# A change to a kernel

A Trainium2 kernel in Tile. Each change is traced through the code before it is run; then its result is given, and at the end why.

## The inputs

From the reference program:

~~~python
D_MODEL = 1024
BATCH = 1
SEQ = 256
DEPTH = 2
N_A = DEPTH // 2
N_B = DEPTH - N_A
CONV_WIDTH = 31
N_HEADS = 8
HEAD_DIM = 64
V_DIM = 2 * HEAD_DIM
QK_WIDTH = 2 * N_HEADS * HEAD_DIM
V_WIDTH = N_HEADS * V_DIM
N_BUCKETS = 32
MAX_DISTANCE = 128
Q_BLOCK = 128
N_EXPERTS = 16
N_GROUPS = 4
EXPERTS_PER_GROUP = N_EXPERTS // N_GROUPS
TOP_K = 2
D_EXPERT = 512
ALPHA = (2.0 * DEPTH) ** 0.25
BETA = (8.0 * DEPTH) ** -0.25
LN_EPS = 1e-5
DEPTH_2 = 1
N_META = 16
SSD_HEAD_DIM = 64
SSD_INNER = D_MODEL
SSD_HEADS = SSD_INNER // SSD_HEAD_DIM
SSD_GROUPS = 2
SSD_STATE = 128
SSD_CONV = 4
CHUNK = 128
SB_HEAD_DIM = 64
SB_WIDTH = D_MODEL
SB_HEADS = SB_WIDTH // SB_HEAD_DIM
MIX_WIDTH = SSD_INNER + SB_WIDTH
D_FF = 256 * ((8 * D_MODEL // 3 + 255) // 256)
FFN_CONV = 3
EPS = 1e-6
XBC_WIDTH = SSD_INNER + 2 * SSD_GROUPS * SSD_STATE
OFF_Z = 0
OFF_XBC = OFF_Z + SSD_INNER
OFF_DT = OFF_XBC + XBC_WIDTH
OFF_Q = OFF_DT + SSD_HEADS
OFF_K = OFF_Q + SB_WIDTH
OFF_V = OFF_K + SB_WIDTH
def setup_inputs(seed=0):
    out = dict(first_inputs(seed))
    for name, value in second_inputs(seed + 1).items():
        if name != "x":
            out[name + "_2"] = value
    return out
def setup_inputs(seed=0):
    import zlib
    import numpy as np
    out = dict(_drawn_inputs(seed))
    spreads = {}
    factors = {'b_subln_g': 2.852, 'ssd_conv_b_2': 6.832, 'ffn_conv_b_2': 8.0}
    for name, (base, spread) in spreads.items():
        noise = np.random.default_rng([zlib.crc32(name.encode()), seed]).standard_normal(out[name].shape)
        drawn = base * np.exp(spread * noise) if base else spread * noise
        out[name] = __import__('jax').numpy.asarray(drawn.astype(out[name].dtype))
    for name, factor in factors.items():
        out[name] = (out[name] * factor).astype(out[name].dtype)
    return out
~~~

## The kernel

This version passes the check below. Parts that the changes do not touch are left out, as marked.

~~~python
import math
from contextlib import ExitStack
import ml_dtypes
import numpy as np
import concourse.bass as bass
import concourse.tile as tile
from concourse import mybir
F32 = mybir.dt.float32
FR = mybir.dt.float32r
BF16 = mybir.dt.bfloat16
I32 = mybir.dt.int32
AF = mybir.ActivationFunctionType
ALU = mybir.AluOpType
AX = mybir.AxisListType
P = 128
D = 1024
KT = D // P
T = 256
TB = T // P
# ... lines 20 to 24 left out
NE = 16
NG = 4
EG = 4
DE = 512
# ... lines 29 to 57 left out
NM = L - M0
# ... lines 59 to 79 left out
def shape_constants():
    i = np.arange(P)
    tie = np.where(np.arange(4)[None, :] < np.arange(4)[:, None], 0.0, np.finfo(np.float32).tiny)
    last = np.ones((P, 3))
    last[:112, 2] = 0.0
    return {
# ... lines 86 to 88 left out
        "e": {"tri": i[:, None] <= i[None, :], "mean": np.full((P, P), 1.0 / D), "ntri": -(i[:, None] >= i[None, :]).astype(np.float32),
              "ones": np.ones((P, P)), "nones": -np.ones((P, P)), "last": last},
# ... lines 91 to 205 left out
class Net:
    LAG = LAGS[0]
    def __init__(self, tc, I, out, dbg=None):
        self.tc = tc
        self.nc = tc.nc
        self.I = I
# ... lines 212 to 215 left out
        self.live = []
# ... lines 217 to 221 left out
        self.held = {}
# ... lines 223 to 228 left out
        self.held[name] = pool.tile(list(src.shape), BF16 if name[-1] == "b" else F32, name=name)
        dma(self.held[name], src)
    def col(self, name, j=0, n=1):
        g, at = COL_AT[name]
        return self.held[f"cols_{g}"][:, at + j:at + j + n]
    def cst(self, name):
        g, at, n = CST_AT[name]
        return self.held[f"cst_{g}"][:, at:at + n]
    def row(self, name, pool, tag, late=False):
        at, n = ROW_AT[name]
# ... lines 239 to 246 left out
    def pool(self, ctx, name, bufs, side="right", **k):
        return ctx.enter_context(self.tc.tile_pool(name=name, bufs=bufs, side=side, reuse_waits="tile", **k))
# ... lines 249 to 273 left out
        t = self.rings[ring].tile([P, 2, 1024], F32, tag="unit", name=f"u_{nm}_{i}")
# ... lines 275 to 282 left out
    def open_ring(self, ctx, ring, n):
        self.flush()
        self.rings[ring] = self.pool(ctx, ring, n, side="left")
        last = min(self.issued + n, len(self.plan))
        while self.issued < last:
# ... lines 288 to 301 left out
    def after(self, ins, prev):
        self.tc.add_manual_dep(ins.ins, prev.ins.name, mybir.DependencyInfo(mybir.DependencyClass.NoSync, mybir.DependencyReason.DATA), reason="order")
        return ins
    def expect(self, label, prev, engines=(mybir.EngineType.PE,)):
# ... lines 306 to 308 left out
        self.tc.add_manual_dep(hint, prev.ins.name, mybir.DependencyInfo(mybir.DependencyClass.NoSync, mybir.DependencyReason.DATA), reason="order")
# ... lines 310 to 318 left out
    def split_half(self, w, s, lo=None, pin=None):
# ... lines 320 to 324 left out
        if pin:
            self.after(c, pin)
# ... lines 327 to 334 left out
    def mm3(self, ps, lh, ll, rh, rl, first, last):
# ... lines 336 to 338 left out
        mm(ps, ll, rh, start=False, stop=last)
# ... lines 340 to 465 left out
    def inject(self, name):
        xs = [self.act.tile([P, D], F32, tag=f"xacc{tb}", name=f"inj_{name}{tb}") for tb in range(TB)]
# ... lines 468 to 473 left out
    def first_loads(self, between=lambda: None):
# ... lines 475 to 478 left out
        between()
# ... lines 480 to 509 left out
    def phase_a(self, late, early, c3):
# ... lines 511 to 536 left out
        def shifted(j):
            w = e2.tile([P, NC, QT], F32, tag="band", name=f"band{j}")
            c = self.col("w_dw", conv_pe.index(j) * NC, NC)
            self.after(nc.gpsimd.tensor_tensor(w, lanes, c.unsqueeze(2).to_broadcast([P, NC, QT]), ALU.mult), glu)
# ... lines 541 to 570 left out
        res = [self.act.tile([P, D], F32, tag=f"xacc{tb}", name=f"res{tb}") for tb in range(TB)]
        n = [self.act.tile([P, D], F32, tag=f"x{tb}", name=f"n{tb}") for tb in range(TB)]
        for j in range(KT):
# ... lines 574 to 586 left out
            if tap:
                self.after(glu, tap)
            for i in range(CONV_RUNS[j]):
                tap = next(taps)
                if i == 0:
                    self.after(tap, glu)
# ... lines 593 to 598 left out
        bp2 = self.row("b_pw2", self.yy, "yl", late=True)
# ... lines 600 to 608 left out
        self.normalize(halves, n, "a", AF.Silu)
# ... lines 610 to 614 left out
        def evac(j, pt):
            s = a2.tile([P, T], F32, tag="sil", name=f"sil{j}")
            nc.scalar.activation(s, pt, AF.Silu, bias=self.col("a_b", j), scale=self.col("a_g", j))
# ... lines 618 to 652 left out
    def mix_rows(self, l, late=True):
        return [self.row(f"mix_{c}{l}", self.yy, t, late) for c, t in (("g", "yh"), ("b", "yl"))]
    def moe(self, l, n, gname, bname, last_rings, rows):
        nc = self.nc
        with ExitStack() as ctx:
            b1 = self.pool(ctx, f"mb1_{l}", 1)
            b2 = self.pool(ctx, f"mb2_{l}", 2)
            self.LAG = LAGS[1]
            self.retire = {r: f"moe{l}" for r in last_rings}
            xacc = n
            xnh, xnl = [], []
            for tb in range(TB):
                xnh.append(self.act.tile([P, D], FR, tag=f"x{tb}", name=f"nh_{l}{tb}"))
                xnl.append(b1.tile([P, D], FR, tag=f"nl{tb}", name=f"nl_{l}{tb}"))
                nc.scalar.activation(xnh[tb], n[tb], AF.Copy)
            g_row, b_row = rows
            x1T = b1.tile([P, KT, T], F32, tag="xe", name=f"x1T{l}")
            def evac(j, pt):
                d = x1T[:, j]
                if j // 2 % 2 == 0:
                    nc.vector.tensor_scalar(d, pt, self.col(gname, j), self.col(bname, j), op0=ALU.mult, op1=ALU.add)
                else:
                    nc.scalar.activation(d, pt, AF.Identity, bias=self.col(bname, j), scale=self.col(gname, j))
            self.to_fm(n, evac, f"x1T{l}")
            lg = self.bank(f"lg{l}")
            for k in range(KT):
                r = slice(32 * (k % 4), 32 * (k % 4) + 32)
                nc.tensor.matmul(lg[r, :T], self.col("router_w", NE * k, 32), x1T[:, k], start=k < 4, stop=k >= 4)
            lgs = b1.tile([P, T], F32, tag="h", name=f"lgs{l}")
            nc.scalar.activation(lgs, lg[:, :T], AF.Copy)
            pa = self.bank(f"aff{l}")
            for tb in range(TB):
                nc.tensor.matmul(pa[:, tb * NE:(tb + 1) * NE], lgs[:, tb * P:(tb + 1) * P], self.col("groups", 0, NE), start=True, stop=True)
            aff = b1.tile([P, TB, NE], F32, name=f"affs{l}")
            nc.scalar.activation(aff, pa[:, :TB * NE].rearrange("p (t e) -> p t e", t=TB), AF.Sigmoid)
            self.warm(W["lg"])
            for tb in range(TB):
                self.tc.keep_in_program_order(nc.vector.tensor_tensor(xnl[tb], n[tb], xnh[tb].bitcast(F32), ALU.subtract))
            idg = b1.tile([P, TB, P + 2 * NE], FR, name=f"idg{l}")
            identr = idg[:, 0, :P]
            nc.gpsimd.tensor_copy(idg[:, :, :P], self.ident.unsqueeze(1).to_broadcast([P, TB, P]))
            posm, nmax, gates = self.route(l, b1, aff)
            gate_hl = idg[:, :, P:].rearrange("p t (e s) -> p t e s", s=2)
            nc.vector.tensor_copy(gate_hl[:, :, :, 0], gates)
            nc.vector.tensor_tensor(gate_hl[:, :, :, 1], gates, gate_hl[:, :, :, 0].bitcast(F32), ALU.subtract)
            sTs = b1.tile([P, 2, TB, P], FR, tag="sT", name=f"sT{l}")
            def select(g):
                st = b1.tile([P, TB, 4, CAP], FR, tag="S", name=f"S{l}{g}")
                for tb in range(TB):
                    nc.vector.tensor_tensor(st[:, tb], self.cst("iota").unsqueeze(1).to_broadcast([P, 4, CAP]),
                                            posm[:, tb, 4 * g:4 * g + 4].unsqueeze(2).to_broadcast([P, 4, CAP]), ALU.is_equal)
                return st
            def gather(g, st, steps=range(KT // 2), xe=None):
                if xe is None:
                    xe = b1.tile([P, KT, 2 * P], F32, tag="xe", name=f"xe{l}{g}")
                for i in steps:
                    px = self.bank(f"px{l}{g}{i}").rearrange("p (k s) -> p k s", k=2)
                    for k in range(2):
                        j = 2 * i + k
                        c = slice(j * P, (j + 1) * P)
                        for tb in range(TB):
                            sel = st[:, tb].rearrange("p e s -> p (e s)")
                            i0 = nc.tensor.matmul(px[:, k], xnh[tb][:, c], sel, start=tb == 0, stop=False)
                            if g:
                                self.after(i0, self.upped)
                            nc.tensor.matmul(px[:, k], xnl[tb][:, c], sel, start=False, stop=tb == TB - 1)
                        if k:
                            nc.scalar.activation(xe[:, j], px[:, k], AF.Identity, bias=self.col(bname, j), scale=self.col(gname, j))
                        else:
                            self.taken = nc.vector.tensor_scalar(xe[:, j], px[:, k], self.col(gname, j), self.col(bname, j), op0=ALU.mult, op1=ALU.add)
                return xe
            def slots(p, st):
                pt = self.bank(f"pst{l}{p}")[:, :TB * (P + 2 * NE)].rearrange("p (t s) -> p t s", t=TB)
                sT = sTs[:, p % 2]
                q = 2 * (p % 2)
                gc = b2.tile([P, 1], F32, tag="gc", name=f"gc{l}{p}")
                for tb in range(TB):
                    nc.tensor.matmul(pt[:, tb], st[:, tb, q:q + 2].rearrange("p e s -> p (e s)"), idg[:, tb], start=True, stop=True)
                nc.vector.tensor_copy(sT, pt[:, :, :P])
                for e in range(2):
                    r = slice(64 * e, 64 * e + 64)
                    at = P + 4 * p + 2 * e
                    nc.vector.tensor_reduce(gc[r], pt[r, :, at:at + 2], AX.XY, ALU.add)
                return sT, gc
            def col2(ps, a, b, ra, rb, first, last):
                nc.tensor.matmul(ps[0:64], a, ra, start=first, stop=last)
                self.upped = nc.tensor.matmul(ps[64:128], b, rb, start=first, stop=last)
            def both(i, k):
                return [w.rearrange("p (k n) -> p k n", k=k) for w in self.unit(f"moe{l}", i)]
            def up(p, q, xe, name):
                ps = self.bank(f"{name}{l}{p}")
                for h in range(2):
                    for s in range(2):
                        wa, wb = both(12 * p + 4 * q + 2 * h + s, 2)
                        for kk in range(2):
                            k = 4 * h + 2 * s + kk
                            o = P * (p % 2)
                            col2(ps, xe[:, k, o:o + 64], xe[:, k, o + 64:o + 128], wa[:, kk], wb[:, kk], k == 0, k == KT - 1)
                return ps
            def combine(yh, yl, sT, p, last=None, tbs=range(TB)):
                pin = (lambda ins: self.after(ins, self.upped)) if last and p < 7 or tbs == [0] else lambda ins: None
                for tb in tbs:
                    for nh in range(2):
                        pc = last[tb][nh] if last else self.bank(f"pc{l}{p}{tb}{nh}")
                        s = slice(nh * 512, nh * 512 + 512)
                        pin(nc.tensor.matmul(pc, sT[:, tb], yh[:, s], start=not last, stop=False))
                        pin(nc.tensor.matmul(pc, sT[:, tb], yl[:, s], start=False, stop=not last or p == 7))
                        if not last:
                            nc.vector.tensor_tensor(xacc[tb][:, s], pc, xacc[tb][:, s], ALU.add)
            st = select(0)
            self.preload(AF.Silu)
            xe = gather(0, st)
            for tb in range(TB):
                self.after(nc.vector.scalar_tensor_tensor(xacc[tb], n[tb], ALPHA, g_row, op0=ALU.mult, op1=ALU.mult), self.taken)
                nc.vector.scalar_tensor_tensor(xacc[tb], b_row, ALPHA, xacc[tb], op0=ALU.mult, op1=ALU.add)
            prev = sums = None
            def split(tb, high, low, eng):
                xh, xl = [self.act.tile([P, D], FR, tag=t, name=f"x{c}_{l}{tb}") for c, t in (("h", high), ("l", low))]
                nc.scalar.activation(xh, xacc[tb], AF.Copy)
                eng.tensor_tensor(xl, xacc[tb], xh.bitcast(F32), ALU.subtract)
                return xh, xl
            def residual(tb, xh, xl):
                for nh in range(2):
                    s = slice(nh * 512, (nh + 1) * 512)
                    nc.tensor.matmul(sums[tb][nh], identr, xh[:, s], start=True, stop=False)
                    nc.tensor.matmul(sums[tb][nh], identr, xl[:, s], start=False, stop=False)
            for p in range(8):
                if p == 7:
                    parts = split(0, "x0", "x1", nc.gpsimd)
                pg = up(p, 0, xe, "pg")
                if p == 7:
                    sums = [[self.bank(f"sum{l}{tb}{nh}") for nh in range(2)] for tb in range(TB)]
# ... lines 785 to 795 stand in the diff
                if p % 2 and p < 7:
                    st = select(p // 2 + 1)
                if p == 7:
                    self.preload("natural_log_exp_and_others")
                nc.vector.tensor_tensor(h, h, pu, ALU.mult)
                if p == 0:
                    sg = {0: slots(0, st)}
                elif p % 2 and p < 7:
                    xe = gather(p // 2 + 1, st, range(3 if p == 1 else 4))
                else:
                    combine(*prev, sums, [0])
                pt = self.bank(f"pht{l}{p}").rearrange("p (k s) -> p k s", k=4)
                for k in range(4):
                    nc.tensor.transpose(pt[:, k], h[:, k * P:(k + 1) * P], self.ident)
                hT = b1.tile([P, 4, P], F32, tag="h", name=f"hT{l}{p}")
                nc.scalar.activation(hT[:, 0:2], pt[:, 0:2], AF.Copy)
                nc.vector.tensor_copy(hT[:, 2:4], pt[:, 2:4])
                if p == 0:
                    sg[1] = slots(1, st)
                elif p == 1:
                    gather(1, st, range(3, 4), xe)
                if p > 1:
                    combine(*prev, sums, range(TB) if p % 2 and p < 7 else [1])
                if 0 < p < 7:
                    sg[p + 1] = slots(p + 1, st)
                sT, gc = sg.pop(p)
                py = [self.bank(f"py{l}{p}{nh}") for nh in range(2)]
                for hh in range(2):
                    for kk in range(2):
                        wa, wb = both(12 * p + 8 + 2 * hh + kk, 1)
                        k = 2 * hh + kk
                        for nh in range(2):
                            s = slice(nh * 512, nh * 512 + 512)
                            col2(py[nh], hT[:, k, 0:64], hT[:, k, 64:128], wa[:, 0, s], wb[:, 0, s], k == 0, k == 3)
                yh = self.yy.tile([P, D], FR, tag="yh", name=f"yh{l}{p}")
                yl = self.yy.tile([P, D], FR, tag="yl", name=f"yl{l}{p}")
                for nh in range(2):
                    s = slice(nh * 512, nh * 512 + 512)
                    nc.scalar.activation(yh[:, s], py[nh], AF.Copy, scale=gc)
                    nc.vector.scalar_tensor_tensor(yl[:, s], py[nh], gc, yh[:, s].bitcast(F32), op0=ALU.mult, op1=ALU.subtract)
                prev = (yh, yl, sT, p)
            combine(*prev, sums)
            if f"y{2 * l + 1}0" in self.dbg:
                for tb in range(TB):
                    t = self.act.tile([P, D], F32, tag=f"xacc{tb}", name=f"d_{l}{tb}")
                    for nh in range(2):
                        nc.vector.tensor_copy(t[:, nh * 512:(nh + 1) * 512], sums[tb][nh])
                    self.dump(f"y{2 * l + 1}{tb}", t)
        self.LAG = LAGS[0]
        return [self.act.tile([P, D], F32, tag=f"xacc{tb}", name=f"y_{l}{tb}") for tb in range(TB)], sums
    def rank(self, pool, v, n, name):
        nc = self.nc
        g = v.shape[1]
        vi = v.unsqueeze(2).to_broadcast([P, g, n, n])
        vj = v.unsqueeze(3).to_broadcast([P, g, n, n])
        tie = self.cst("tie").rearrange("p (j i) -> p j i", j=4)[:, :n, :n].unsqueeze(1).to_broadcast([P, g, n, n])
        d = pool.tile([P, g, n, n], F32, tag="h", name=f"rkd_{name}")
        nc.vector.tensor_tensor(d, vi, vj, ALU.subtract)
        nc.vector.tensor_tensor(d, d, tie, ALU.is_ge)
        rk = pool.tile([P, g, n], F32, tag=f"rk{g}", name=f"rk_{name}")
        nc.vector.tensor_reduce(rk, d, AX.X, ALU.add)
        return rk
    def route(self, l, b1, aff):
        nc = self.nc
        t1 = lambda name, shape, dt=F32, tag=None: b1.tile(shape, dt, tag=tag or name, name=f"{name}{l}")
        sel = t1("sel", [P, TB * NG, EG])
        nc.vector.tensor_tensor(sel.rearrange("p (t g) e -> p t (g e)", t=TB), aff, self.rbias.unsqueeze(1).to_broadcast([P, TB, NE]), ALU.add)
        rk = self.rank(b1, sel, EG, f"e{l}")
        top = t1("top", [P, TB * NG, EG])
        nc.vector.scalar_tensor_tensor(sel, rk, 1.5, sel, op0=ALU.is_lt, op1=ALU.mult)
        gs = t1("gs", [P, TB, NG])
        nc.vector.tensor_reduce(gs.rearrange("p t g -> p (t g)"), sel, AX.X, ALU.add)
        nc.vector.tensor_scalar(top, rk, 1.5, None, op0=ALU.is_lt)
        rg = self.rank(b1, gs, NG, f"g{l}")
        mask = t1("mask", [P, TB, NE], tag="sel")
        maskb = t1("maskb", [P, TB, NE], BF16)
        for m in (maskb, mask):
            nc.vector.scalar_tensor_tensor(m.rearrange("p t (g e) -> p (t g) e", g=NG), rg.rearrange("p t g -> p (t g)").unsqueeze(2).to_broadcast([P, TB * NG, EG]),
                                           0.5, top, op0=ALU.is_lt, op1=ALU.mult)
        pp = self.bank(f"pos{l}")
        nc.tensor.matmul(pp[:, 0:16], self.cst("before"), maskb[:, 0], start=True, stop=True)
        nc.tensor.matmul(pp[:, 16:32], self.cst("ones_b"), maskb[:, 0], start=True, stop=False)
        nc.tensor.matmul(pp[:, 16:32], self.cst("before"), maskb[:, 1], start=False, stop=True)
        nc.tensor.matmul(pp[:, 32:48], self.cst("ones_b"), maskb[:, 0], start=True, stop=False)
        nc.tensor.matmul(pp[:, 32:48], self.cst("ones_b"), maskb[:, 1], start=False, stop=True)
        nmf = t1("nmf", [P, 1])
        nc.vector.tensor_reduce(nmf, pp[:, 32:48], AX.X, ALU.max)
        nmax = t1("nmax", [P, 1], I32)
        nc.vector.tensor_copy(nmax, nmf)
        posm = t1("posm", [P, TB, NE])
        nc.vector.scalar_tensor_tensor(posm, pp[:, 0:32].rearrange("p (t e) -> p t e", t=TB), 1.0, mask, op0=ALU.add, op1=ALU.mult)
        self.warm(W["pos"][l])
        gates = t1("gates", [P, TB, NE])
        nc.vector.tensor_tensor(gates, aff, mask, ALU.mult)
        gsum = t1("gsum", [P, TB])
        nc.vector.tensor_reduce(gsum, gates, AX.X, ALU.add)
        nc.vector.reciprocal(gsum, gsum)
        nc.vector.tensor_tensor(gates, gates, gsum.unsqueeze(2).to_broadcast([P, TB, NE]), ALU.mult)
        return posm, nmax, gates
    def overflow(self, l, b1, xnh, xnl, identr, gname, bname, posm, gates, nmax, xacc):
        nc, tc = self.nc, self.tc
# ... lines 897 to 903 stand in the diff
        with tc.If(count > CAP, label=f"over{l}"):
            gov = b1.tile([P, TB, NE], F32, tag="top", name=f"gov{l}")
            nc.vector.scalar_tensor_tensor(gov, posm, CAP + 0.5, gates, op0=ALU.is_gt, op1=ALU.mult)
            for tb in range(TB):
                xT = self.yy.tile([P, D], F32, tag="yl", name="ovx").rearrange("p (k n) -> p k n", k=KT)
                for h in range(2):
                    pt = self.bank("ovt").rearrange("p (k s) -> p k s", k=4)
                    for k in range(4):
                        j = 4 * h + k
                        c = slice(j * P, (j + 1) * P)
                        nc.tensor.matmul(pt[:, k], xnh[tb][:, c], identr, start=True, stop=False)
                        nc.tensor.matmul(pt[:, k], xnl[tb][:, c], identr, start=False, stop=True)
                        nc.vector.tensor_scalar(xT[:, j], pt[:, k], self.col(gname, j), self.col(bname, j), op0=ALU.mult, op1=ALU.add)
                with tc.For_i(0, NE // 2) as p:
                    for s in range(2):
                        pq = []
                        for q in range(2):
                            ps = self.bank(f"ov{q}")
                            for k in range(KT):
                                nc.tensor.matmul(ps, xT[:, k], chunk(p, 4 * q + 2 * (k // 4) + s, k % 4), start=k == 0, stop=k == KT - 1)
                            pq.append(ps)
                        hh = self.yy.tile([P, 2, DE], F32, tag="yh", name="ovh")
                        h, hT = hh[:, 0], hh[:, 1].rearrange("p (k s) -> p k s", k=4)
                        nc.scalar.activation(h, pq[0], AF.Silu)
                        nc.vector.tensor_tensor(h, h, pq[1], ALU.mult)
                        pt = self.bank("ovt").rearrange("p (k s) -> p k s", k=4)
                        for k in range(4):
                            nc.tensor.transpose(pt[:, k], h[:, k * P:(k + 1) * P], self.ident)
                        nc.vector.tensor_copy(hT, pt)
                        for nh in range(2):
                            ps = self.bank("ovy")
                            for k in range(4):
                                nc.tensor.matmul(ps, hT[:, k], chunk(p, 8 + 2 * (k // 2) + s, 2 * (k % 2) + nh), start=k == 0, stop=k == 3)
                            x = xacc[tb][:, nh * 512:(nh + 1) * 512]
                            nc.vector.scalar_tensor_tensor(x, ps, gov[:, tb, s:s + 1], x, op0=ALU.mult, op1=ALU.add)
                    sh = b1.tile([P, NE - 2], F32, tag="sel", name="ovsh")
                    nc.vector.tensor_copy(sh, gov[:, tb, 2:])
                    nc.vector.tensor_copy(gov[:, tb, :NE - 2], sh)
    def attention(self, n, c3):
        nc = self.nc
        late, early = ExitStack(), ExitStack()
        a = self.pool(late, "pcl", 1)
        self.wsp = self.pool(late, "wspc", 3)
        e1 = self.pool(early, "pce", 1)
        if self.vecd is None:
            list(self.rel_bias(e1))
        e2 = self.pool(early, "pce2", 2)
        e4 = self.pool(early, "pce4", 4)
        g_row = self.row("ffn_g0", self.yy, "yh")
        b_row = self.row("ffn_b0", self.yy, "yl")
        top = ExitStack()
        ex = self.pool(top, "pcx", 1)
        xh = ex.tile([P, KT, T], FR, name="cxh")
        xl = ex.tile([P, KT, T], FR, name="cxl")
        def evac(j, pt):
            t = e4.tile([P, 384], F32, tag="e", name=f"xt{j}")[:, :T]
            self.moved = nc.scalar.activation(t, pt, AF.Identity, bias=self.col("ffn_b0", j), scale=self.col("ffn_g0", j))
            nc.vector.tensor_copy(xh[:, j], t)
            (nc.gpsimd if j in (1, 3, 5) else nc.vector).tensor_tensor(xl[:, j], t, xh[:, j].bitcast(F32), ALU.subtract)
        w0 = self.unit("wk", 0)
        ahead = [self.split_half(w0, 0, nc.gpsimd, self.rooted), self.split_half(w0, 1, nc.vector, self.scaled)]
        self.to_fm(n, evac, "x2T")
        first = [(nc.vector, self.moved)]
        lp = self.row("lam", e1, "lam").rearrange("p (a b d) -> p a b d", a=2, b=2)
        lpp = e1.tile([P, 2, 64], F32, name="lpp")
        le = self.tiny.tile([P, 2], F32, tag="le", name="le")
        nlam = e1.tile([P, 1], F32, name="nlam")
        gl = e1.tile([P, 1], F32, name="gl")
        xacc = n
        def dense(nm, u, done):
            w = None if ahead else self.unit(nm, u)
            if nm == "wk":
                pb = self.bank(f"{nm}{u}").rearrange("p (s t) -> p s t", s=2)
            for s in range(2):
                if nm == "wq":
                    pb = {s: self.bank(f"{nm}{u}{s}")[:, :T]}
                wh, wl = [t.rearrange("p (k m) -> p k m", k=KT) for t in (ahead.pop(0) if ahead else self.split_half(w, s, *first.pop() if first else ()))]
                for k in range(KT):
                    self.mm3(pb[:, s] if nm == "wk" else pb[s], wh[:, k], wl[:, k], xh[:, k], xl[:, k], k == 0, k == KT - 1)
                if nm == "wq":
# ... lines 984 to 1095 left out
        for tb in range(TB):
            self.tc.keep_in_program_order(nc.vector.scalar_tensor_tensor(xacc[tb], n[tb], ALPHA, g_row, op0=ALU.mult, op1=ALU.mult))
            nc.vector.scalar_tensor_tensor(xacc[tb], b_row, ALPHA, xacc[tb], op0=ALU.mult, op1=ALU.add)
# ... lines 1099 to 1117 left out
        add = lambda tb, nh, pp: nc.vector.tensor_tensor(
            xacc[tb][:, nh * 512:(nh + 1) * 512], pp, xacc[tb][:, nh * 512:(nh + 1) * 512], ALU.add)
# ... lines 1120 to 1131 left out
        self.norm_rows(xacc, "l1", AF.Sigmoid)
        late.close()
        self.open_ring(c3, "ring4", RING4)
        return xacc
# ... lines 1136 to 1158 left out
    def mixer(self, ctx, n, hT, xih, xil, e1):
# ... lines 1160 to 1168 left out
        def sumsq(name, src, k, last, w):
            sq = s2.tile([P, L], F32, tag="sq", name=f"sq_{name}{k}")[:, :w]
            nc.scalar.activation(sq, src, AF.Square)
            if name == "m" and last:
# ... lines 1173 to 1206 left out
        def dense(done, at=0, n=L, nm="win", rhs=None):
# ... lines 1208 to 1222 left out
        def conv(t, dst):
            def done(pb):
# ... lines 1225 to 1231 left out
                st["silu"] = nc.scalar.activation(dst, pb, AF.Silu)
# ... lines 1233 to 1283 left out
        def ssd_dt2():
# ... lines 1285 to 1296 left out
            v.tensor_tensor(dt, dt, self.cst("last").unsqueeze(2).to_broadcast([P, 3, SH]), ALU.mult)
# ... lines 1298 to 1315 left out
        def ssd_exp():
            st["exp"] = nc.scalar.preload_act_table_set("natural_log_exp_and_others")
            self.after(st["exp"], st["silu"])
# ... lines 1319 to 1351 left out
        prev = [self.act.tile([P, D], F32, tag=f"xacc{c}", name=f"prev{c}") for c in range(2)]
        def states(g):
# ... lines 1354 to 1357 left out
            nc.scalar.activation(prev[0][:, s], ps[0], AF.Copy)
            v3 = lambda t: t.rearrange("p (h d) -> p h d", h=8)
            nc.vector.tensor_tensor(v3(prev[1][:, s]), v3(ps[0]), cdec[:, 8 * g:8 * g + 8].unsqueeze(2).to_broadcast([P, 8, 64]), ALU.mult)
            nc.vector.tensor_tensor(prev[1][:, s], ps[1], prev[1][:, s], ALU.add)
        tiles = [(8, BC[:, 0]), (9, BC[:, 1]), (10, BC[:, 2]), (11, BC[:, 3])] + [(t, xs[:, t]) for t in range(KT)]
# ... lines 1363 to 1407 left out
        def ssd_head(h):
# ... lines 1409 to 1413 left out
            self.after(nc.scalar.activation(E, E, AF.Exp), st["exp"])
            if i == 0:
                yd[j] = self.bank(f"yd{j}")
                for c, (q, w) in enumerate(QC[1:]):
                    mm(yd[j][:, q + YO:q + YO + w], prev[c][:, j * P:(j + 1) * P], BC[:, 2 + g, q + M0:q + M0 + w], start=True, stop=True)
                eA = s2.tile([P, W2], F32, tag="eA", name=f"eA{j}")
                for e in range(2):
                    r = slice(64 * e, 64 * e + 64)
                    self.after(nc.scalar.activation(eA[r], a[r, e, NM - W2:], AF.Exp), st["exp"])
# ... lines 1423 to 1491 left out
        def zdone(j):
            def done(pb):
# ... lines 1494 to 1496 left out
                st["silu"] = nc.scalar.activation(zf, zf, AF.Silu)
# ... lines 1498 to 1523 left out
        dense(late.append, at=M0, n=NM)
        sb_out(KT - 1)
        self.dump("ysb", oh.bitcast(F32))
        self.preload(AF.Silu)
# ... lines 1528 to 1534 left out
        self.after(nc.scalar.preload_act_table_set("natural_log_exp_and_others"), st["silu"])
        self.rsqrt_wide(pmb, rbs, NM, "sb")
        yh, yl = xih[:, :, :NM], xil[:, :, :NM]
        for j in range(KT):
# ... lines 1539 to 1541 left out
            self.tc.keep_in_program_order(nc.scalar.activation(yh[:, j], y[:, j], AF.Copy, scale=self.col("ssd_g", j)))
            nc.vector.scalar_tensor_tensor(yl[:, j], y[:, j], self.col("ssd_g", j), yh[:, j].bitcast(F32), op0=ALU.mult, op1=ALU.subtract)
# ... lines 1544 to 1547 left out
        for j in range(KT):
# ... lines 1549 to 1558 left out
            dense(mdone, n=NM, rhs=(yh, yl), nm="wout")
# ... lines 1560 to 1565 left out
    def ffn(self, hT, mixT, e1):
        nc = self.nc
        with ExitStack() as ctx:
# ... lines 1569 to 1585 left out
            def squares():
                for j in range(KT):
                    sq = f2.tile([P, NM], F32, tag="sq", name=f"sq_f{j}")
                    q = nc.scalar.activation(sq, hT[:, j, M0:], AF.Square)
                    if j == 0:
                        self.after(q, copied)
# ... lines 1592 to 1601 left out
            def halves(js):
                out = []
                for j, s in js:
# ... lines 1605 to 1608 left out
                    out.append((wh, wl, self.bank(f"up{j}{s}")[:, :n], NM - n))
# ... lines 1610 to 1678 left out
            self.after(nc.scalar.preload_act_table_set("natural_log_exp_and_others"), self.gelu)
# ... lines 1680 to 1686 left out
    I = {}
    for name, v in arrays.items():
        I[name] = nc.dram_tensor(f"in_{name}", v.shape, mybir.dt.from_np(v.dtype), kind="ExternalInput").ap()
# ... lines 1690 to 1694 left out
~~~

## The check

Each version is built for the chip and then run in the instruction-level simulator with its race detector on. The run must end, and the outputs must be finite and agree with the reference within bounds. A version can fail by a data race, a semaphore race, a deadlock, NaN or inf, wrong values, a read of memory that it has not written, or a refusal by the build. The simulator fills memory that was never written with NaN and refuses most reads of bytes that still belong to an earlier tile. Tile gives a tile its slot at its first write; tiles of one tag take their slots in the order in which the code first writes them, while other ready work may be reordered; a deadlock over slots is found when the kernel is built.

## Change 1, to the kernel above

~~~diff
--- before.py
+++ after.py
@@ -785,11 +785,13 @@
                     residual(0, *parts)
                     parts = split(1, "xacc0", "x0", nc.vector)
                 h = b1.tile([P, DE], F32, tag="h", name=f"h{l}{p}")
-                nc.scalar.activation(h, pg, AF.Silu)
-                if p == 1:
+                if p != 1:
+                    nc.scalar.activation(h, pg, AF.Silu)
+                else:
                     self.expect(f"over{l}", self.upped)
+                    self.overflow(l, b1, xnh, xnl, identr, gname, bname, posm, gates, nmax, xacc)
+                    nc.scalar.activation(h, pg, AF.Silu)
                     combine(*prev)
-                    self.overflow(l, b1, xnh, xnl, identr, gname, bname, posm, gates, nmax, xacc)
                 pu = up(p, 1, xe, "pu")
                 if p == 7:
                     residual(1, *parts)
@@ -897,7 +899,7 @@
         units = self.I[f"moe{l}"]
         def chunk(p, i, kk):
             i, kk = i - i % 2 + kk // 2, i % 2 * 2 + kk % 2
-            w = b1.tile([P, DE], F32, tag="S", name="ovw")
+            w = b1.tile([P, DE], F32, tag="ovw", name="ovw")
             nc.sync.dma_start(w, units[bass.ds(p * 12 + i, 1), :, kk * 512:(kk + 1) * 512].rearrange("o p n -> p (o n)"))
             return w
         count = nc.values_load(nmax[0:1, 0:1], min_val=0, max_val=T)
~~~

### Trace

1. Hunks.
   - Hunk 1 (loop body): for `p == 1`, `overflow` moves ahead of the Silu that reads `pg` and ahead of `combine(*prev)`. It touches the bank of `pg`, `h` (tag "h"), `xacc`, and the `yy` tags "yh" and "yl". Other values of `p` keep the Silu where it was.
   - Hunk 2 (`chunk`): the streamed tile `ovw` moves from tag "S" to its own tag "ovw" in `b1`, shape [128, 512] F32.

2. Is `h` still written for every `p`? For 0 and 2..7 the `p != 1` branch runs `nc.scalar.activation(h, pg, AF.Silu)`. For 1 the same line stands after the overflow. `nc.vector.tensor_tensor(h, h, pu, ALU.mult)` therefore always has a writer before it. The Silu is outside the `If`, so a skipped block cannot leave `h` unwritten.

3. Does `pg` survive the block? It is one PSUM bank whose remaining reader is the later Silu, so its release waits for that read and it holds one of 8 banks. Inside, the overflow asks for `ov0`, `ov1`, `ovt` and `ovy`, each read by Vector or Scalar within the block. At least four live banks fit beside `pg`, if only the tiles live at once count. The body of `bank` is left out, but slots come from a free pool.

4. The tag "ovw": 512*4 = 2048 bytes per partition with one buffer. `dma_start(w, ...)` writes it before each matmul reads it, under the same name. Leaving "S" drops the wait on `st`, but `slots(0, st)` and `slots(1, st)` have their own dependencies, and `select(1)` writes "S" after the overflow. SBUF grows by 2 KiB; the pool totals are left out, so no sum can be formed.

5. Does `xacc` come out right? Previously the combine added expert pair 0 and then the overflow added its terms. Now the order is reversed. Both are read-modify-write adds on Vector into the same tile, ordered by the tracked dependency. Only fp32 rounding changes, and the initial ALPHA writes precede the loop.

6. Which tiles does `combine(*prev)` still need? At `p == 1`, `prev` is `(yh, yl, sT, 0)`, made at the end of trip 0 by `self.yy.tile(..., tag="yh")` and `tag="yl"`. Its matmuls `pin(nc.tensor.matmul(pc, sT[:, tb], yh[:, s], ...))` and the `yl` one now follow the overflow in the code.

7. What does the overflow take from the same pool? `xT = self.yy.tile([P, D], F32, tag="yl", name="ovx")`, and per half-iteration `hh = self.yy.tile([P, 2, DE], F32, tag="yh", name="ovh")`; each is 4096 bytes, the size of `yh` and `yl`. With one slot per tag, `ovx` at its first write (the `tensor_scalar` of `tb` 0) needs `yl` of trip 0 released. That release waits for the four `yl` matmuls of the combine behind the block. In the old order those came first.

8. How many slots does `yy` have? Its creation is left out. The printed schedule works with one: trip 0's `yh` follows the last read of `g_row`; trips 2, 4 and 6 run `combine(*prev, sums, [0])` then `[1]` before the new `yh`; trips 3 and 5 combine both blocks before it; trip 7 likewise. Nothing printed ever holds two live tiles of one tag in `yy`, and the reuse of these tags for rows and overflow scratch points to scarce space. One slot is likely, not proven.

9. Could the scheduler hoist the combine's matmuls ahead of the `If` and so free `yl`? They need banks for `pc`. If `bank` uses one tag, `pc` is first written after the `ovt`, `ov` and `ovy` tiles, since first writes of a tag keep code order. The `If` also schedules as one unit, so the matmuls cannot slip between its instructions. The adds into `xacc` additionally wait for the overflow. Under one slot the cycle stands: `ovx` waits for `yl`, `yl` for the combine, and the combine for the block.

10. Weighing. Dataflow, operands and values close in steps 2 to 5. The slot cycle of steps 7 to 9 would be met at build time, whether or not any expert overflows at run time. It rests on the unseen buffer count of `yy`, which the printed lines suggest is one. The 2 KiB of growth is a lesser risk of refusal. The forecast is a deadlock over the "yl" slot.

Verdict before the run: it deadlocks (chance of passing: 33 in 100).

### Result

The version deadlocked.

~~~text
DeadlockException: Deadlock detected!
Tile u_moe0_36_2121 (needed by I-2122, InstDMACopy from kernel.py::282) is waiting for a slot of tag 'unit' of pool 'ring4' (bufs=2); all of that tag's slots are held by u_moe0_17_1335, u_moe0_18_1337.
Tile S02_2397 (needed by I-2398, InstTensorTensor from kernel.py::702) is waiting for a slot of tag 'S' of pool 'mb1_0' (bufs=1); all of that tag's slots are held by S01_2133.
Tile ovx_1659 (needed by I-1656, BassTileConditionalBlock from kernel.py::906) is waiting for a slot of tag 'yl' of pool 'yy' (bufs=1); all of that tag's slots are held by yl00_1610.
Tile u_moe0_35_2115 (needed by I-2116, InstDMACopy from kernel.py::282) is waiting for a slot of tag 'unit' of pool 'ring1' (bufs=3); all of that tag's slots are held by u_moe0_16_1330, u_moe0_19_1515, u_moe0_20_1521.
Tile u_moe0_40_2211 (needed by I-2212, InstDMACopy from kernel.py::282) is waiting for a slot of tag 'unit' of pool 'ring2' (bufs=8); all of that tag's slots are held by u_moe0_21_1527, u_moe0_22_1536, u_moe0_23_1542, u_moe0_24_1548, u_moe0_25_1554, u_moe0_32_1628, u_moe0_33_1634, u_moe0_34_2109.
Tile u_moe0_45_2248 (needed by I-2249, InstDMACopy from kernel.py::282) is waiting for a slot of tag 'unit' of pool 'ring3' (bufs=2); all of that tag's slots are held by u_moe0_26_1585, u_moe0_27_1591.
Tile u_moe0_47_2263 (needed by I-2264, InstDMACopy from kernel.py::282) is waiting for a slot of tag 'unit' of pool 'ring5' (bufs=4); all of that tag's slots are held by u_moe0_28_1597, u_moe0_29_1603, u_moe0_30_1616, u_moe0_31_1622.
If the tiles on a line above must be live at the same time, raise bufs= for their tag or give some of them another tag.
  line 1693, in kernel: with tile.TileContext(nc) as tc:
~~~

## Trying a fix

Steps 6 to 9 found this cycle. The message settles the open count: `yy` has bufs=1, tag "yl" is held by `yl00_1610`, and `ovx_1659` of the conditional block waits for it. The repair must put trip 0's `combine(*prev)` before `self.overflow`; separate scratch tags would cost two 4096-byte tiles.

~~~diff
--- before.py
+++ after.py
@@ -790,7 +790,7 @@
                 else:
                     self.expect(f"over{l}", self.upped)
+                    combine(*prev)
                     self.overflow(l, b1, xnh, xnl, identr, gname, bname, posm, gates, nmax, xacc)
                     nc.scalar.activation(h, pg, AF.Silu)
-                    combine(*prev)
                 pu = up(p, 1, xe, "pu")
                 if p == 7:
~~~

The last readers of `yh00` and `yl00` then precede the block, so `ovh` and `ovx` can take the single slots. The overflow still stands before the Silu in the code, and `ovw` keeps its own tag. Two risks remain: `pg` may hold one of eight PSUM banks when the block is to start, where likely about four more are live at once, and the new tag adds 2048 bytes per partition to `mb1_0`, beside pools whose totals are left out. A pass is likely, with SBUF space the main doubt. Chance of passing: 80 in 100.

The patched version passed the check.

The pass confirms that restoring `combine(*prev)` ahead of `self.overflow` breaks the cycle; the version was not run on a chip. The patch cures the fault and gives up one part of the change, the overflow ahead of the combine. "The repair must put" is too strong: the same sentence names separate scratch tags, which were not tried. The bank count in the forecast was a guess at left-out lines.

## Why change 1 failed

A tile's first write needs a slot whose earlier tile has had its last read, and an `If` is scheduled as one unit. Here tag "yl" has one slot: `ovx`, which the block writes, waits for `yl` of trip 0, whose last reads are the `yl` matmuls of the combine that the change put behind the block. Before the change, `combine(*prev)` stood ahead of `self.overflow`, so the scratch tiles met slots whose readers were already placed. What kept the combine's matmuls from being issued ahead of the block is not printed.

On a chip. The build stops while the instructions are being ordered, so no program exists and nothing reaches a chip.

The trace in hindsight. The trace's forecast was right. Steps 7 and 9 decided it. Step 8 guessed one slot because the pool's creation is left out, and the message settles that doubt.

The growth of 2 KiB that steps 4 and 10 left open was no obstacle: the patched version keeps that hunk and passed.

Step 3's bank count and step 9's single bank tag rest on the left-out body of `bank`. The wait of the adds into `xacc` in step 9 needs neither, but the adds do not read `yl`, so that wait alone does not hold the slot.

To carry over. When a block that takes scratch from a shared pool tag is moved ahead of the last readers of that tag's live tile, check the tag's buffer count and whether those readers can still be issued before the block.
